# A change to a kernel

A Trainium2 kernel in raw Bass. Each change is traced through the code before it is run; then its result is given, and at the end why.

## The inputs

From the reference program:

~~~python
D_MODEL = 1024
BATCH = 1
SEQ = 2048
DEPTH = 2
CHUNK = 64
N_META = 16
Q_BLOCK = 128
N_MIXERS = 2
MLA_HEADS = 16
QK_NOPE = 64
QK_ROPE = 32
V_HEAD = 64
Q_LORA = 384
KV_LORA = 256
MLA_WIDTH = MLA_HEADS * V_HEAD
MLA_IN = Q_LORA + KV_LORA + QK_ROPE + MLA_WIDTH
ROPE_BASE = 10000.0
CONV_WIDTH = D_MODEL
CONV_K = 3
CONV_IN = 4 * CONV_WIDTH
DN_ALPHA = (2 * DEPTH) ** 0.25
DN_BETA = (8 * DEPTH) ** -0.25
N_MLA_LAYERS = (DEPTH + 1) // 2
N_CONV_LAYERS = DEPTH // 2
LN_EPS = 1e-5
RMS_EPS = 1e-6
NEG_INF = -1e30
kernel_name = 'chunked_mla_shortconv_deepnorm_trunk'
_drawn_inputs = setup_inputs
def setup_inputs(seed: int = 0) -> dict:
    key = jax.random.key(seed)
    ks = jax.random.split(key, 20)
    f32 = jnp.float32
    nrm = lambda k, shape, s: jax.random.normal(k, shape, f32) * s
    x = nrm(ks[0], (BATCH, SEQ, D_MODEL), 1.0)
    offset = jax.random.randint(ks[1], (BATCH, 1), 0, 8, dtype=jnp.int32) * CHUNK
    positions = (offset + jnp.arange(SEQ, dtype=jnp.int32)[None, :]).astype(jnp.int32)
    meta_tokens = nrm(ks[2], (N_META, D_MODEL), 1.0)
    ln_g = 1.0 + nrm(ks[3], (DEPTH, D_MODEL), 0.02)
    ln_b = nrm(ks[4], (DEPTH, D_MODEL), 0.02)
    mla_w_in = nrm(ks[5], (N_MLA_LAYERS, D_MODEL, MLA_IN), D_MODEL ** -0.5)
    mla_q_norm_g = 1.0 + nrm(ks[6], (N_MLA_LAYERS, Q_LORA), 0.02)
    mla_w_uq = nrm(ks[7], (N_MLA_LAYERS, Q_LORA, MLA_HEADS * (QK_NOPE + QK_ROPE)), Q_LORA ** -0.5)
    mla_kv_norm_g = 1.0 + nrm(ks[8], (N_MLA_LAYERS, KV_LORA), 0.02)
    mla_w_uk = nrm(ks[9], (N_MLA_LAYERS, KV_LORA, MLA_HEADS * QK_NOPE), KV_LORA ** -0.5)
    mla_w_uv = nrm(ks[10], (N_MLA_LAYERS, KV_LORA, MLA_HEADS * V_HEAD), KV_LORA ** -0.5 * DN_BETA)
    mla_w_o = nrm(ks[11], (N_MLA_LAYERS, MLA_WIDTH, D_MODEL), MLA_WIDTH ** -0.5 * DN_BETA)
    conv_w_in = nrm(ks[12], (N_CONV_LAYERS, D_MODEL, CONV_IN), D_MODEL ** -0.5)
    conv_w = nrm(ks[13], (N_CONV_LAYERS, CONV_K, CONV_WIDTH), CONV_K ** -0.5)
    conv_w_out = nrm(ks[14], (N_CONV_LAYERS, CONV_WIDTH, D_MODEL), CONV_WIDTH ** -0.5 * DN_BETA)
    return {'x': x, 'positions': positions, 'meta_tokens': meta_tokens,
            'ln_g': ln_g, 'ln_b': ln_b,
            'mla_w_in': mla_w_in, 'mla_q_norm_g': mla_q_norm_g, 'mla_w_uq': mla_w_uq,
            'mla_kv_norm_g': mla_kv_norm_g, 'mla_w_uk': mla_w_uk, 'mla_w_uv': mla_w_uv,
            'mla_w_o': mla_w_o,
            'conv_w_in': conv_w_in, 'conv_w': conv_w, 'conv_w_out': conv_w_out}
def setup_inputs(seed=0):
    import zlib
    import numpy as np
    out = dict(_drawn_inputs(seed))
    spreads = {}
    factors = {'meta_tokens': 8.0,
     'mla_w_in': 5.577,
     'mla_q_norm_g': 8.0,
     'mla_w_uq': 6.371,
     'mla_kv_norm_g': 8.0,
     'mla_w_uk': 6.791,
     'mla_w_uv': 5.574,
     'mla_w_o': 5.581}
    for name, (base, spread) in spreads.items():
        noise = np.random.default_rng([zlib.crc32(name.encode()), seed]).standard_normal(out[name].shape)
        drawn = base * np.exp(spread * noise) if base else spread * noise
        out[name] = __import__('jax').numpy.asarray(drawn.astype(out[name].dtype))
    for name, factor in factors.items():
        out[name] = (out[name] * factor).astype(out[name].dtype)
    return out
~~~

## The kernel

This version passes the check below. Parts that the changes do not touch are left out, as marked.

~~~python
import concourse.bass as bass
import numpy as np
from concourse import mybir
from collections import namedtuple
from contextlib import ExitStack
F32 = mybir.dt.float32
F32R = mybir.dt.float32r
I32 = mybir.dt.int32
ALU = mybir.AluOpType
ACT = mybir.ActivationFunctionType
AX = mybir.AxisListType.X
P = 128
D = 1024
KD = D // P
SEQ, META = 2048, 16
# ... lines 16 to 18 left out
HEADS, NOPE, ROPE, VH = 16, 64, 32, 64
PAIRS = HEADS // 2
QL, KVL = 384, 256
KQ, KKV = QL // P, KVL // P
# ... lines 23 to 27 left out
HALF = 512
NT = SEQ // P
# ... lines 30 to 43 left out
CA = 258
NCA = T // CA
# ... lines 46 to 52 left out
    tiles = [(0, META)] + [(META + P * b, P) for b in range(SEQ // P)]
    return [(t0, n) for t0, n in tiles if c * CA < t0 + n <= c * CA + CA]
def outputs_of(kind, g):
# ... lines 56 to 59 left out
    keys = [("k", m, None, "ACT" if m % 2 else "DVE") for m in range(PAIRS)]
    return keys + [("v", b, half, "ACT") for b in range(len(value_tiles(g))) for half in range(2)]
OUTS = [(kind, g) + o for kind, g in STEPS_P if kind != "p" for o in outputs_of(kind, g)]
# ... lines 63 to 65 left out
STAGE = 8
def stage_slots():
    slot, stores, after, at = [], [0] * STAGE, [], 0
    last, queries_stored = [None] * STAGE, []
    for o in OUTS:
        n = 2 if o[2] in "vr" else 1
        at = (at + n - 1) // n * n % STAGE
# ... lines 73 to 81 left out
        at = (at + n) % STAGE
    return slot, after, [16 * n for n in stores], queries_stored
SLOT, SLOT_AFTER, STORED, QUERIES_STORED = stage_slots()
W_BIG = [("x", m) for m in range(3)] + [("uk", k) for k in range(KKV)] + [("uv", k) for k in range(KKV)] + \
        [("x", m) for m in range(3, 8)]
PIECES = [(name, n, i % 2 * 2, 2) for i, (name, n) in enumerate(W_BIG)] + \
# ... lines 88 to 92 left out
    last, loads, free, value = [-1] * 4, [0] * 4, [], []
    for i, (_, _, q, n) in enumerate(PIECES):
# ... lines 95 to 111 left out
def load_queries(sp, raw, h, queries, semaphore, parts=range(3)):
    qn_d, qc_d, qs_d = queries
    at = 32 * (h % 4)
    of = qn_d[h // 2, 64 * (h % 2):64 * (h % 2) + 64, :], qc_d[h // 4, at:at + 32, :], qs_d[h // 4, at:at + 32, :]
    for n in parts:
        sp.dma_start(raw[(0, 64, 96)[n]:(64, 96, P)[n], :], of[n]).then_inc(semaphore, 16)
def load_values(sp, raw_v, h, v_d, semaphore, parts=range(3)):
    cols = slice(h * VH, h * VH + VH)
    blocks = raw_v.rearrange("p (b d) -> p b d", d=VH)
# ... lines 121 to 126 left out
def stage_p(nc, own, dram):
# ... lines 128 to 130 left out
    stored = own.stored
    with ExitStack() as ctx:
        sb = lambda n, s, d=F32: ctx.enter_context(nc.sbuf_tensor(n, s, d))
        sem = lambda n: ctx.enter_context(nc.semaphore(n))
# ... lines 135 to 137 left out
        banks = ctx.enter_context(nc.psum_tensor("p_banks", [P, 8, HALF], F32))
# ... lines 139 to 146 left out
        first_in, first_hi, first_split = (sem("p_first_" + n) for n in ("in", "hi", "split"))
# ... lines 148 to 168 left out
        def piece_to(i, lo):
            name, n, _, _ = PIECES[i]
# ... lines 171 to 175 left out
        def stage_of(r, rows=P):
            return stage[0:rows, SLOT[r] * CA:SLOT[r] * CA + (HALF if OUTS[r][2] == "v" else CA)]
        def bank_of(r, rows=P):
# ... lines 179 to 189 left out
        def _(sp):
            def load_piece(i):
                if PIECE_FREE[i]:
                    sp.wait_ge(w_split, PIECE_FREE[i])
                name, n, q, _ = PIECES[i]
# ... lines 195 to 201 left out
            def store(r):
                kind, g, what, m, half, _ = OUTS[r]
                sp.wait_ge(taken[TAKER[r]], TAKEN[r])
                if what == "v":
                    t0, rows = value_tiles(g)[m]
# ... lines 207 to 270 left out
        def _(pool):
# ... lines 272 to 283 left out
        def _(act):
# ... lines 285 to 315 left out
            def take(r):
                rows = rows_of(r)
# ... lines 318 to 322 left out
            def split_half_x0(n):
                act.wait_ge(x0_in[n], 16)
                nc.scalar.activation(x_hi[:, 0, 4 * n:4 * n + 4], x_raw[:, 4 * n:4 * n + 4, :], ACT.Copy).then_inc(xh_done, 1)
            def first_keys():
                act.wait_ge(first_in, FIRST_KEYS)
                act.wait_ge(made, OUTS_OF["o", LAST_P][-1] + 1)
                nc.scalar.activation(k_hi[:, 0, :], rot[:, :], ACT.Copy).then_inc(first_hi, 1)
                nc.scalar.activation(k_hi[64:P, 1, :], rot[64:P, :], ACT.Copy).then_inc(first_hi, 1)
            def first_queries():
                act.wait_ge(first_in, FIRST_KEYS + 48)
                nc.scalar.activation(q_hi[:, 0, :], rot[:, :], ACT.Copy).then_inc(first_hi, 1)
# ... lines 334 to 340 left out
            for kind, g in STEPS_P:
                if kind == "p":
                    if g == 0:
                        continue
                    if g == 1:
# ... lines 346 to 350 left out
                        for half in range(2):
                            for part in range(2):
                                nc.scalar.activation(rot[64 * part:64 * part + 32, half * HALF_T:half * HALF_T + HALF_T],
                                                     ang[64 * half + 32 * part:64 * half + 32 * part + 32, :], ACT.Sin).then_inc(sined, 1)
# ... lines 355 to 361 left out
                else:
# ... lines 363 to 366 left out
                    keys = g < NCA
# ... lines 368 to 390 left out
        def _(pe):
# ... lines 392 to 422 left out
            def make(r):
                kind, g, what, m, half, _ = OUTS[r]
                rows = rows_of(r)
# ... lines 426 to 433 left out
                elif what == "v":
                    t0, _ = value_tiles(g)[m]
# ... lines 436 to 472 left out
        def _(dve):
# ... lines 474 to 492 left out
            def keep_key():
                dve.wait_ge(proj, 3)
                dve.wait_ge(angle_step, 1)
                nc.vector.tensor_copy(kt, banks[:, 2, 0:CA]).then_inc(k_turned, 1)
# ... lines 497 to 511 left out
            def mean_taken(g):
                dve.wait_ge(mean, g + 1)
                nc.vector.tensor_scalar(ms, banks[:, 3, 0:CA], RMS_EPS, None, ALU.add).then_inc(ms_done, 1)
# ... lines 515 to 520 left out
            def normalise(g):
                n, first = tiles_of(g), 0 if g < NCA else KKV
# ... lines 523 to 528 left out
            def take(r):
                dve.wait_ge(made, r + 1)
                for s, n in SLOT_AFTER[r]:
                    dve.wait_ge(stored[s], n)
# ... lines 533 to 539 left out
            def split_half_x0(n):
                dve.wait_ge(xh_done, n + 1)
                part = slice(4 * n, 4 * n + 4)
                ins = nc.vector.tensor_tensor(x_lo[:, 0, part], x_raw[:, part, :], x_hi[:, 0, part].bitcast(F32), ALU.subtract)
                ins.then_inc(x_split, 1)
            def first_keys():
                dve.wait_ge(first_hi, 2)
                nc.vector.tensor_tensor(k_lo[:, 0, :], rot[:, :], k_hi[:, 0, :].bitcast(F32), ALU.subtract).then_inc(first_split, 1)
                nc.vector.tensor_tensor(k_lo[64:P, 1, :], rot[64:P, :], k_hi[64:P, 1, :].bitcast(F32), ALU.subtract).then_inc(first_split, 1)
            def first_queries():
                dve.wait_ge(first_hi, 3)
                nc.vector.tensor_tensor(q_lo[:, 0, :], rot[:, :], q_hi[:, 0, :].bitcast(F32), ALU.subtract).then_inc(first_split, 1)
# ... lines 552 to 560 left out
            for kind, g in STEPS_P:
# ... lines 562 to 602 left out
                if g >= NCA:
# ... lines 604 to 619 left out
                    continue
                first = 1
                for r in mine[0:first]:
# ... lines 623 to 625 left out
                for r in mine[first:first + 1]:
# ... lines 627 to 629 left out
                for r in mine[first + 1:first + 2]:
                    take(r)
                split_weights(extra[0:2])
                for r in mine[first + 2:first + 3]:
# ... lines 634 to 637 left out
                for r in mine[first + 3:first + 4]:
# ... lines 639 to 641 left out
                for r in mine[first + 4:]:
                    take(r)
PSLOTS = 14
Own = namedtuple("Own", "region big_hi big_lo rot work small w_raw x_raw stage means gains rope small_b raw_v o_b o_t p ident stored o_out r_out gate_out meta meta_in")
GROUND_P = 2 * P + KKV + KQ + 3
def own_memory(nc, ctx, outer, ident, ground, big_hi, big_lo):
    sb = lambda n, s, d=F32: ctx.enter_context(nc.sbuf_tensor(n, s, d))
    sem = lambda n: outer.enter_context(nc.semaphore(n))
    region = sb("region", [P, 8 * T], F32R)
    sizes = [T, 2 * KQ * CA, 6 * CA, 4 * HALF, KD * CA, STAGE * CA]
    arena = ground[:, 0:sum(sizes)]
    rot, work, small, w_raw, x_raw, stage = (arena[:, sum(sizes[:n]):sum(sizes[:n + 1])] for n in range(6))
    raw_v = work[:, 0:(NT + 1) * VH]
    o_b, o_t = (arena[:, at:at + 2 * P + META] for at in (T + (NT + 1) * VH, T + (NT + 1) * VH + 2 * P + META))
    p = arena[:, sum(sizes) - PSLOTS * HALF:].rearrange("p (a b) -> p a b", b=HALF)
    means, g_sb, rc = (ground[:, sum(sizes) + at:sum(sizes) + to] for at, to in ((0, 2 * P), (2 * P, 2 * P + KKV + KQ), (2 * P + KKV + KQ, GROUND_P)))
    return Own(region, big_hi, big_lo, rot, work, small, w_raw, x_raw, stage, means.rearrange("p (a c) -> p a c", c=P), g_sb, rc, ground[:, sum(sizes):], raw_v, o_b, o_t, p, ident,
               [sem(f"stored{i}") for i in range(STAGE)],
               [sem(f"o_out{i}") for i in range(2)], sem("r_out"), sem("gate_out"), work[:, 2 * P:2 * P + (KD + 3) * META].rearrange("p (a t) -> p a t", t=META), sem("meta_in"))
# ... lines 661 to 663 left out
UNIT_CHUNKS = [(2,), (2, 2), (3, 3), (2, 3, 3), (3, 3, 4), (3, 3, 3, 3), (3, 3, 4, 4), (3, 3, 3, 3, 4)]
UNITS = len(UNIT_CHUNKS)
RING, MAXCH = 5, 5
META_TILE = NT
# ... lines 668 to 679 left out
LAG = {"T": 9, "P": 6, "H": 6, "C": 1, "L": 10, "A": 2}
def blocks_of(u, x):
    b0 = sum(UNIT_CHUNKS[u][:x])
    return ([(0, META, 0)] if x == 0 else []) + [(META + P * b, P, b + 1) for b in range(b0, b0 + UNIT_CHUNKS[u][x])]
def tile_blocks(u, j, x):
    if j == META_TILE:
# ... lines 686 to 691 stand in the diff
    return (0, META) if j == META_TILE else (META + P * j, P)
def tile_columns(u, j):
    first = 2 * P if j == META_TILE else P * (j % 2)
    return slice(first, first + tile_tokens(j)[1])
def chunk_count(u, j):
    return 1 if j == META_TILE else len(UNIT_CHUNKS[u])
SCORES = [(h, u, j, x) for h in range(HEADS) for u in range(UNITS) for j in unit_tiles(u) for x in range(chunk_count(u, j))]
SCORE_AT = {s: n for n, s in enumerate(SCORES)}
PRODUCTS = [(h, u, x) for h in range(HEADS) for u in range(UNITS) for x in range(len(UNIT_CHUNKS[u]))]
# ... lines 701 to 706 stand in the diff
PRODUCTS_PER_HEAD = len(PRODUCTS) // HEADS
def same_parity(n):
    return n // 2 + 1 + (n // UNITS + 1 if n % 2 == 0 else 0)
def steps(order):
    count = {}
    lagging = [n < LAG.get(letter, 0) for i, letter in enumerate(order) for n in [order[:i].count(letter)]]
    first = [letter for letter, late in zip(order, lagging) if not late]
    last = [letter for letter, late in zip(order, lagging) if late]
    out = []
    for letter in first + list(order) * (HEADS - 1) + last:
# ... lines 717 to 725 left out
FIRST_STAGED = (PSLOTS * HALF - STAGE * CA) // HALF
def stage_b(nc, own, dram):
    k_d, v_d, queries, z_d, w_o, o_d, r_d, g_d = dram
    ident, wo_hi, wo_lo, raw, raw_v, p, o_b, o_t = own.ident, own.big_hi, own.big_lo, own.rot, own.raw_v, own.p, own.o_b, own.o_t
    stored = own.stored
    k_hi, k_lo, q_hi, q_lo = first_parts(own)
    raw_w = own.work[:, 0:D]
    with ExitStack() as ctx:
        sb = lambda n, s, d=F32: ctx.enter_context(nc.sbuf_tensor(n, s, d))
        sem = lambda n: ctx.enter_context(nc.semaphore(n))
        v = sb("b_v", [P, 2, NT + 1, 2 * VH], F32R)
        pt_hi, pt_lo = sb("b_pt_hi", [P, 2, 8 * P], F32R), sb("b_pt_lo", [P, 2, 8 * P], F32R)
        sizes = [2 * MAXCH, 8, 2 * (NT + 1) * MAXCH, 2 * (NT + 1), 1]
        cmax, nmax, csum, r_sb, zero = (own.small_b[:, sum(sizes[:i]):sum(sizes[:i + 1])] for i in range(5))
        cmax, r_sb = (a.rearrange("p (a b) -> p a b", a=2) for a in (cmax, r_sb))
        csum = csum.rearrange("p (a b c) -> p a b c", a=2, c=MAXCH)
        banks = ctx.enter_context(nc.psum_tensor("b_ring", [P, RING, HALF], F32))
        tb = ctx.enter_context(nc.psum_tensor("b_transposed", [P, 2, 4, P], F32))
        ob = ctx.enter_context(nc.psum_tensor("b_o_ps", [P, HALF], F32))
# ... lines 745 to 750 stand in the diff
        scores, m_done, exps = sem("b_scores"), sem("b_m_done"), sem("b_exps")
        t_done, pt_hi_done, pt_split, pv_done = sem("b_t_done"), sem("b_pt_hi_done"), sem("b_pt_split"), sem("b_pv_done")
        o_copied, o_done, o_out = sem("b_o_copied"), sem("b_o_done"), own.o_out
        r_done, r_out, dve_step = sem("b_r_done"), own.r_out, sem("b_dve_step")
        r_turned, r_copied = sem("b_r_turned"), sem("b_r_copied")
        r_t = own.work[0:NT + 1, 0:P]
        gate_in, weighted, gated, sums_set = (sem("b_" + n) for n in ("gate_in", "weighted", "gated", "sums_set"))
        gate_out = own.gate_out
        block = ctx.enter_context(nc.Block())
        raw_v_blocks = raw_v.rearrange("p (b d) -> p b d", d=VH)
        half = lambda n: slice(64 * (n % 2), 64 * (n % 2) + 64)
        unit_width = lambda n: 2 * P + META if n % UNITS == 0 else 2 * P
# ... lines 763 to 768 stand in the diff
        def _(sp):
            def next_keys(h):
                if h:
                    sp.wait_ge(q_split, h)
                if h >= 3:
                    sp.wait_ge(gate_out, 16 * (2 * h - 4))
                sp.dma_start(raw[0:64, :], k_d[(h + 1) // 2, 64 * ((h + 1) % 2):64 * ((h + 1) % 2) + 64, :]).then_inc(raw_in, 16)
            def next_queries(h, parts):
                sp.wait_ge(k_split, h + 1)
# ... lines 778 to 784 stand in the diff
                    sp.wait_ge(v_split, h)
                load_values(sp, raw_v, h + 1, v_d, raw_v_in, parts)
            def next_weights(h):
                sp.wait_ge(v_split, h + 1)
                sp.dma_start(raw_w, w_o[h]).then_inc(raw_v_in, 16)
            def output(n):
                h, u = n // UNITS, n % UNITS
                sp.wait_ge(o_done, n + 1)
                rows = o_d[h // 2, 64 * (h % 2):64 * (h % 2) + 64, :]
                t0 = META + 2 * P * u
                sp.dma_start(rows[:, t0:t0 + 2 * P], o_t[half(n), 0:2 * P]).then_inc(o_out[n % 2], 16)
                if u == 0:
                    sp.dma_start(rows[:, 0:META], o_t[half(n), 2 * P:]).then_inc(o_out[n % 2], 16)
            def sums(h):
                sp.wait_ge(r_done, h + 1)
                sp.dma_start(r_d[h:h + 1, META:T].rearrange("a (j p) -> p (a j)", p=P), r_sb[:, h % 2, 0:NT], allow_slow_non_contiguous=True).then_inc(r_out, 16)
                sp.dma_start(r_d[h:h + 1, 0:META].rearrange("a p -> p a"), r_sb[0:META, h % 2, NT:], allow_slow_non_contiguous=True).then_inc(r_out, 16)
            def last_sums():
                sp.wait_ge(r_copied, 1)
                sp.dma_start(r_d[HEADS - 1:HEADS, META:T].rearrange("a (j p) -> (a j) p", p=P), r_t[0:NT, :]).then_inc(r_out, 16)
                sp.dma_start(r_d[HEADS - 1:HEADS, 0:META], r_t[NT:NT + 1, 0:META]).then_inc(r_out, 16)
            def meta_tile():
                sp.wait_ge(gate_out, 16 * (2 * HEADS - 4))
                sp.dma_start(own.meta[:, 0:KD - 1], g_d[0:KD - 1, :, 0:META].rearrange("k p t -> p k t")).then_inc(own.meta_in, 16)
                sp.dma_start(own.meta[:, META_GATE], z_d[KD - 1, :, 0:META]).then_inc(own.meta_in, 16)
                for n in range(2):
                    sp.wait_ge(o_out[0], 16 * same_parity((HEADS - 1 - n) * UNITS))
                sp.dma_start(own.meta[:, META_LAST], o_d[KD - 1, :, 0:META]).then_inc(own.meta_in, 16)
            def meta_sums():
                sp.wait_ge(r_out, 32 * HEADS)
                for e in range(2):
                    sp.dma_start(own.meta[64 * e:64 * e + 64, META_SUMS], r_d[HEADS - 2 + e:HEADS - 1 + e, 0:META].to_broadcast([64, META])).then_inc(own.meta_in, 16)
            def ungated(m):
                pair = m // 4
                if m == 0:
                    for s in range(STAGE):
                        sp.wait_ge(stored[s], STORED[s])
                if m % 4 == 0:
                    sp.wait_ge(r_out, 32 * (2 * pair + 2))
                    sp.wait_ge(o_out[0], 16 * same_parity((2 * pair + 2) * UNITS - 2))
                    sp.wait_ge(o_out[1], 16 * same_parity((2 * pair + 2) * UNITS - 1))
                if m:
                    sp.wait_ge(gate_out, 16 * m)
                sp.wait_ge(q_split, min(m // 2 + 3, HEADS - 1))
                sp.dma_start(raw_gate[:, 0], o_d[pair, :, gate_cols(m)]).then_inc(gate_in, 16)
                sp.dma_start(raw_gate[:, 1], z_d[pair, :, gate_cols(m)]).then_inc(gate_in, 16)
                for e in range(2):
                    sp.dma_start(raw_gate[64 * e:64 * e + 64, 2], r_d[2 * pair + e:2 * pair + e + 1, gate_cols(m)].to_broadcast([64, GATE])).then_inc(gate_in, 16)
# ... lines 833 to 835 left out
            for h in range(HEADS):
                for u in range(UNITS):
                    if u == 0 and h + 1 < HEADS:
                        next_keys(h)
                    if u == 2 and h + 1 < HEADS:
                        next_queries(h, (0,))
                    if u == 3 and h + 1 < HEADS:
                        next_queries(h, (1, 2))
                        next_values(h, (0, 1))
                    if u == 4 and h + 1 < HEADS:
# ... lines 846 to 856 left out
                    if h == HEADS - 1 and u == UNITS - 1:
# ... lines 858 to 860 left out
                    output(h * UNITS + u)
# ... lines 862 to 864 left out
        def _(pool):
            nc.gpsimd.memset(zero[:, :], 0.0).then_inc(zero_set, 1)
            pool.wait_ge(zero_set, 1)
            nc.gpsimd.memset(csum[:, :, 0:META_TILE, :], 0.0).then_inc(sums_set, 1)
            nc.gpsimd.memset(csum[:, :, META_TILE, :], 0.25).then_inc(sums_set, 1)
# ... lines 870 to 874 left out
            none = zero[:, 0:1].to_broadcast([P, 2 * VH])
            for par in range(2):
                nc.gpsimd.tensor_tensor(v[:, par, 0, :], none, none, ALU.add).then_inc(sums_set, 1)
# ... lines 878 to 883 left out
            def split_keys(h):
# ... lines 885 to 887 left out
                hi_then(round_hi(nc, k_hi[0:64, h % 2, :], raw[0:64, :], zero[0:64, :]))
                nc.gpsimd.tensor_tensor(k_lo[0:64, h % 2, :], raw[0:64, :], k_hi[0:64, h % 2, :].bitcast(F32), ALU.subtract).then_inc(k_split, 1)
                pool.wait_ge(k_split, h)
            def split_queries(h):
                pool.wait_ge(raw_in, queries_loaded(h))
                hi_then(round_hi(nc, q_hi[:, h % 2, :], raw[:, :], zero))
                nc.gpsimd.tensor_tensor(q_lo[:, h % 2, :], raw[:, :], q_hi[:, h % 2, :].bitcast(F32), ALU.subtract).then_inc(q_split, 1)
                pool.wait_ge(q_split, h)
            def split_values(h):
                pool.wait_ge(raw_v_in, 48 * h + 16 * min(h - 1, WO_PIECES))
                if h >= 2:
                    pool.wait_ge(pv_done, PRODUCTS_PER_HEAD * (h - 1))
# ... lines 900 to 905 stand in the diff
                pool.wait_ge(raw_v_in, 48 * (k + 1) + 16 * (k + 1))
# ... lines 907 to 913 stand in the diff
                    split_queries(h + 1)
                    split_values(h + 1)
                if h >= 2:
                    gate(2 * h - 4)
                if h < WO_PIECES:
# ... lines 919 to 922 left out
        def _(act):
            act.wait_ge(sums_set, 4)
            nc.scalar.activation(v[:, 0, 1:, 0:VH], raw_v_blocks[:, 1:], ACT.Copy).then_inc(first_hi, 1)
            nc.scalar.activation(v[0:META, 0, 0, 0:VH], raw_v_blocks[0:META, 0], ACT.Copy).then_inc(first_hi, 1)
            for letter, n in SCALAR_STEPS:
                if letter == "E":
                    h, u, j, x = SCORES[n]
                    rows, w = tile_tokens(j)[1], sum(b[1] for b in tile_blocks(u, j, x))
                    tile = TILE_NUMBER[h, u, j]
                    if x == 0:
                        act.wait_ge(m_done, tile + 1)
                    if n == FIRST_STAGED:
                        for s in range(STAGE):
# ... lines 936 to 942 stand in the diff
                    if n == LAST_SUMS_AT:
                        act.wait_ge(r_turned, 1)
# ... lines 945 to 955 stand in the diff
                    nc.scalar.activation(o_b[half(n), 0:w], ob[64:P, 0:w], ACT.Copy).then_inc(o_copied, 1)
        @block.tensor
        def _(pe):
            pe.wait_ge(tb_set, 1)
            for letter, n in TENSOR_STEPS:
                if letter == "S":
                    h, u, j, x = SCORES[n]
                    if n and n % PER_HEAD == 0:
                        pe.wait_ge(q_split, h)
                    if n >= RING:
                        pe.wait_ge(exps, n - RING + 1)
                    t0, rows = tile_tokens(j)
                    blocks = tile_blocks(u, j, x)
                    k0, w = blocks[0][0], sum(b[1] for b in blocks)
                    split_matmul(nc, banks[0:rows, n % RING, 0:w], q_hi[:, h % 2, t0:t0 + rows], q_lo[:, h % 2, t0:t0 + rows],
                                 k_hi[:, h % 2, k0:k0 + w], k_lo[:, h % 2, k0:k0 + w], True, True).then_inc(scores, 1)
                elif letter == "T":
                    if n == LAST_SUMS_AT:
# ... lines 974 to 1009 stand in the diff
            steps = [0]
            def then(ins):
                steps[0] += 1
                ins.then_inc(dve_step, 1)
                dve.wait_ge(dve_step, steps[0])
            nc.vector.memset(tb[:, :, :, :], 0.0).then_inc(tb_set, 1)
# ... lines 1016 to 1021 stand in the diff
                    dve.wait_ge(r_out, 32 * (h - 1))
# ... lines 1023 to 1028 stand in the diff
                    if n % PER_HEAD == RING + 3 and h:
                        inverse_sums(h - 1)
                    rows, w, chunks = tile_tokens(j)[1], sum(b[1] for b in tile_blocks(u, j, x)), chunk_count(u, j)
                    tile, bank = TILE_NUMBER[h, u, j], banks[:, n % RING]
                    dve.wait_ge(scores, n + 1)
                    if x == chunks - 1 and j != META_TILE:
                        then(nc.vector.memset(bank[0:64, w - 64:w], MASKED))
                    top = nmax[0:rows, tile % 8:tile % 8 + 1] if chunks == 1 else cmax[0:rows, tile % 2, x:x + 1]
                    ins = nc.vector.tensor_reduce(top, bank[0:rows, 0:w], AX, ALU.max, negate=(chunks == 1))
                    if chunks == 1:
                        ins.then_inc(m_done, 1)
                    elif x == chunks - 1:
                        then(ins)
# ... lines 1042 to 1053 stand in the diff
                    w = unit_width(n)
                    dve.wait_ge(o_copied, n + 1)
                    if n >= 2:
                        dve.wait_ge(o_out[n % 2], 16 * same_parity(n - 2))
                    nc.vector.tensor_tensor(o_t[half(n), 0:w], ob[0:64, 0:w], o_b[half(n), 0:w], ALU.add).then_inc(o_done, 1)
NTC = TP // P
def half_stats(nc, y, stats, half):
    nc.vector.bn_stats(stats[:, 6 * half:6 * half + 6], y[:, half * HALF:half * HALF + HALF])
def row_variance(nc, dve, then, y, stats, var_done):
    dve.drain()
    then(nc.vector.bn_aggr(stats[:, 12:14], stats[:, 0:12]))
    nc.vector.tensor_scalar(stats[:, 14:15], stats[:, 13:14], LN_EPS, None, ALU.add).then_inc(var_done, 1)
def inverse_deviation(nc, dve, then, stats, rooted, root_count):
# ... lines 1067 to 1070 left out
    then(nc.vector.tensor_scalar(stats[:, 17:18], stats[:, 17:18], -0.5, 1.5, ALU.mult, ALU.add))
    then(nc.vector.tensor_tensor(stats[:, 16:17], stats[:, 16:17], stats[:, 17:18], ALU.mult))
def normalise_rows(nc, then, y, stats, gb, affined):
    then(nc.vector.scalar_tensor_tensor(y, y, stats[:, 12:13], gb[0], ALU.subtract, ALU.mult))
    nc.vector.scalar_tensor_tensor(y, y, stats[:, 16:17], gb[1], ALU.mult, ALU.add).then_inc(affined, 1)
# ... lines 1076 to 1078 left out
WD = 344
# ... lines 1080 to 1088 left out
MADE_AT = {nm: i + 1 for i, nm in enumerate(DORDER)}
FIRST_USE = [m for n, m in DORDER if n == 0]
FIRST_AT = {0: 7, 1: 4, 4: 3}
SECOND_AT = {j + 2: m for j, m in enumerate(FIRST_USE)}
next_of = lambda n: n + 1 if n and n + 1 < NPAIRS else None
WORDER = [(0, m) for m in FIRST_USE[:4]]
for i, (n, m) in enumerate(DORDER):
    in_order = ((0, FIRST_AT.get(i)), (1, SECOND_AT.get(i)), (next_of(n), m))
    WORDER += [(k, part) for k, part in in_order if k is not None and part is not None]
SUM_PART_AT = {1: 5, 5: 6, 6: 7, 7: 3}
rows_step = lambda p, j: MADE_AT[PER_PASS * p - 1, 1] + 2 * j
ROWS_AT = {rows_step(p, j): (p, m) for p in range(1, PASSES) for j, m in enumerate(FIRST_USE)}
W_AT = {nm: i + 1 for i, nm in enumerate(WORDER)}
W_SUM = {5: 0, 6: 1, 7: 2, 3: 3}
H_SUM = {5: 0, 6: 1, 7: 2, 4: 3}
GROUND = max(T + 2 * KQ * CA + 6 * CA + 4 * HALF + KD * CA + STAGE * CA + GROUND_P, KD * 2 * WD + 3 * KH * WD + 4 * KH * P)
# ... lines 1105 to 1123 left out
def stage_cde(nc, ident, ground, big, o_out, r_out, gate_out, meta, meta_in, dram):
    x_rows, og_d, o_d, z_d, r_d, ln, h_d, h_t_d, w_conv, taps_d, s_d, g_d, w_out, ln_e, out = dram
    wo_hi, wo_lo = (big[:, n * KD * D:(n + 1) * KD * D].rearrange("p (k c) -> p k c", c=D) for n in range(2))
    with ExitStack() as ctx:
        sb = lambda n, s, d=F32: ctx.enter_context(nc.sbuf_tensor(n, s, d))
        sem = lambda n: ctx.enter_context(nc.semaphore(n))
        part = lambda a, at, n: a[:, at:at + n]
        rows_first = sb("d_rows_first", [P, 4 * KH * WD], F32R)
        gt, g_tiles = sb("c_gt", [P, 4 * KD * P], F32R), sb("c_g", [P, 3 * KD * P], F32R)
        small, tiles = sb("c_small", [P, 9 * P]), sb("c_tiles", [P, 6 * D])
# ... lines 1134 to 1138 left out
        rows, y = ([part(tiles, (2 * i + n) * D, D) for i in range(3)] for n in range(2))
# ... lines 1140 to 1154 left out
        banks = ctx.enter_context(nc.psum_tensor("cd_banks", [P, 8, HALF], F32))
# ... lines 1156 to 1164 left out
        bank = lambda n, m: banks[:, BANK[m][n % 2], 0:WD]
# ... lines 1166 to 1193 left out
        first, second = slice(0, WD), slice(WD, 2 * WD)
# ... lines 1195 to 1207 left out
        def load_sums(queue, i):
            t0, n = tokens(i)
            for e in range(2):
                queue.dma_start(r_in[64 * e:64 * e + 64, i % 3, 0:n], r_d[HEADS - 2 + e:HEADS - 1 + e, t0:t0 + n].to_broadcast([64, n])).then_inc(g_loaded[i % 3], 16)
        @block.sync
        def _(sp):
            def load(i):
                t0, n = tokens(i)
                if i == 1:
                    sp.wait_ge(gate_out, 16 * (2 * HEADS - 4))
# ... lines 1218 to 1221 left out
                if i == 2:
                    sp.wait_ge(r_out, 32 * HEADS)
                if i >= 2:
                    load_sums(sp, i)
                if i == 1:
                    sp.wait_ge(o_out[0], 16 * same_parity(HEADS * UNITS - 2))
                    sp.wait_ge(o_out[1], 16 * same_parity(HEADS * UNITS - 3))
                if i == NTC - 2:
                    sp.wait_ge(o_out[1], 16 * same_parity(HEADS * UNITS - 1))
                sp.dma_start(last_in[:, i % 3, 0:n], o_d[KD - 1, :, t0:t0 + n]).then_inc(g_loaded[i % 3], 16)
            def load_rows(i):
# ... lines 1233 to 1235 left out
                sp.dma_start(rows[i % 3][0:n], x_rows[t0:t0 + n, :]).then_inc(rows_in[i % 3], 16)
# ... lines 1237 to 1265 left out
            sp.dma_start(gb_ln, ln.to_broadcast([P, 2, D])).then_inc(ln_in, 16)
# ... lines 1267 to 1340 left out
            sp.dma_start(e_gb, ln_e.to_broadcast([P, 2, D])).then_inc(e_ln_in, 16)
# ... lines 1342 to 1348 left out
            for half in range(2):
                cols = slice(half * HALF, half * HALF + HALF)
                sp.wait_ge(e_last_affined, half + 1)
                sp.dma_start(out[SEQ - P:SEQ, cols], e_y[:, 1, cols]).then_inc(e_rows_out[1], 16)
# ... lines 1353 to 1355 left out
        def _(act):
            def gate_hi(i):
# ... lines 1358 to 1361 left out
                nc.scalar.activation(gt_hi[:, i % 2, 0:KD - 1, 0:n], gated_raw(i)[:, :, 0:n], ACT.Copy).then_inc(gt_hi_done, 1)
                act.wait_ge(gated, i + 1)
                nc.scalar.activation(gt_hi[:, i % 2, KD - 1, 0:n], last_raw(i)[:, 0:n], ACT.Copy).then_inc(gt_hi_done, 1)
# ... lines 1365 to 1368 left out
            def turn(i):
# ... lines 1370 to 1372 left out
                for half in range(2):
                    act.wait_ge(th_done, 2 * i + half + 1)
                    nc.scalar.activation(ht[:, i % 2, 4 * half:4 * half + 4, 0:n],
                                         h_ps(i, half).rearrange("p (k t) -> p k t", t=P)[:, :, 0:n], ACT.Copy).then_inc(ht_done, 1)
                act.wait_ge(ht_done, 2 * i + 2)
                act.dma_start(h_t_d[:, :, at_row(i):at_row(i) + n].rearrange("k p t -> p k t"), ht[:, i % 2, :, 0:n]).then_inc(ht_out[i % 2], 16)
            def weights_hi(n, m):
# ... lines 1380 to 1387 left out
                nc.scalar.activation(w_hi[m], w_of(n, m), ACT.Copy).then_inc(w_hi_done, 1)
            def rows_hi(p, m):
# ... lines 1390 to 1401 left out
                nc.scalar.activation(h_hi[m], h_of(m), ACT.Copy).then_inc(h_hi_done, 1)
            def copy(n, m):
# ... lines 1404 to 1409 left out
                nc.scalar.activation(u[:, i], bank(n, m), ACT.Copy).then_inc(u_copied, 1)
# ... lines 1411 to 1495 left out
        def _(pe):
            def project(i):
                n = tokens(i)[1]
                pe.wait_ge(gt_split, 2 * i + 2)
                for half in range(2):
                    if i >= 2:
                        pe.wait_ge(y_done, 2 * (i - 2) + half + 1)
                    cols = slice(half * HALF, half * HALF + HALF)
# ... lines 1504 to 1507 left out
            def project_last(i):
                pe.wait_ge(gt_split, 2 * i + 2)
                pe.wait_ge(y_done, 2 * (i - 2) + 2)
                for k in range(KD):
                    for half in range(2):
                        cols = slice(half * HALF, half * HALF + HALF)
# ... lines 1514 to 1536 left out
            for n, m in DORDER:
# ... lines 1538 to 1557 left out
                for k in range(KH):
                    cols = slice(k * P, k * P + P)
# ... lines 1560 to 1580 left out
        def _(dve):
# ... lines 1582 to 1598 left out
            def residual(i):
# ... lines 1600 to 1604 left out
                for half in range(2):
                    cols = slice(half * HALF, half * HALF + HALF)
# ... lines 1607 to 1698 left out
            def later_norm(i, par, last=False):
# ... lines 1700 to 1707 left out
                for half in range(2):
                    cols = slice(half * HALF, half * HALF + HALF)
# ... lines 1710 to 1715 left out
                if last:
                    for half in range(2):
                        cols = slice(half * HALF, half * HALF + HALF)
# ... lines 1719 to 1811 left out
    for at in (0, 64):
# ... lines 1813 to 1835 left out
def program(nc, ins, out):
# ... lines 1837 to 1842 left out
    with ExitStack() as ctx:
        ident = ctx.enter_context(nc.sbuf_tensor("identity", [P, P], F32))
# ... lines 1845 to 1864 left out
~~~

## The check

Each version is built for the chip and then run in the instruction-level simulator with its race detector on. The run must end, and the outputs must be finite and agree with the reference within bounds. A version can fail by a data race, a semaphore race, a deadlock, NaN or inf, wrong values, a read of memory that it has not written, or a refusal by the build. The simulator fills memory that was never written with NaN and refuses most reads of bytes that still belong to an earlier tile. The race detector takes semaphore waits and drains, with what follows from them, as order. Queue order serves between TensorE's matmuls and transposes, except in the row-tile case below; on another engine it does not order a compute instruction's write after an earlier compute instruction's read, whatever the distance. It also counts as data races, when nothing orders them, two engines on one PSUM bank and 32-partition quadrant, reads included; two matmuls from different row tiles of one tiling mode into one bank and quadrant; and two Pool instructions in which different Q7 cores both read or both write the same 16 partitions, the cores being counted from each operand's start partition. A wait on an engine's compute instruction covers its earlier compute instructions. Most reads of SBUF or PSUM bytes last written under another tensor's name are refused, padding included.

## Change 1, to the kernel above

~~~diff
--- before.py
+++ after.py
@@ -686,6 +686,9 @@
         return blocks_of(u, 0)[:1]
     blocks = blocks_of(u, x)
     return blocks[:-1] if j % 2 == 0 and x == len(UNIT_CHUNKS[u]) - 1 else blocks
+def turned_blocks(u, j, x):
+    blocks = tile_blocks(u, j, x)
+    return blocks[1:] if x == 0 and j != META_TILE and j % 2 == 0 else blocks
 def unit_tiles(u):
     return ([META_TILE] if u == 0 else []) + [2 * u, 2 * u + 1]
 def tile_tokens(j):
@@ -701,6 +704,12 @@
 TURNED = [(SCORE_AT[h, u, j, x], g) for g, (h, u, x) in enumerate(PRODUCTS) for j in unit_tiles(u) if x < chunk_count(u, j)]
 TURNED_AT = {n: k for k, (n, _) in enumerate(TURNED)}
 LAST_TURNED = [max(k for k, (_, gg) in enumerate(TURNED) if gg == g) for g in range(len(PRODUCTS))]
+META_AT, META_COPIED = (0, 32), 32
+COPIES = [(SCORE_AT[h, u, 2 * u, 0], SCORE_AT[h, u, 2 * u + 1, 0]) for h in range(HEADS) for u in range(UNITS)]
+COPIES_AT = {max(TURNED_AT[odd] - 3, 0): n for n, (even, odd) in enumerate(COPIES)}
+COPY_OF = {even: n for n, (even, odd) in enumerate(COPIES)}
+def tile_first(j, x):
+    return META_COPIED if x == 0 and j != META_TILE and j % 2 else 0
 UNIT_ENDS = [g for g, (h, u, x) in enumerate(PRODUCTS) if x == len(UNIT_CHUNKS[u]) - 1]
 TILE_NUMBER = {t: n for n, t in enumerate((h, u, j) for h in range(HEADS) for u in range(UNITS) for j in unit_tiles(u))}
 PER_HEAD = len(SCORES) // HEADS
@@ -745,6 +754,7 @@
         raw_in, raw_v_in = sem("b_raw_in"), sem("b_raw_v_in")
         zero_set, tb_set = sem("b_zero_set"), sem("b_tb_set")
         first_hi, first_split, hi_done = sem("b_first_hi"), sem("b_first_split"), sem("b_hi_done")
+        v_again, meta_copied = sem("b_v_again"), sem("b_meta_copied")
         keys_loaded = lambda h: 64 * (h - 1) + 16
         queries_loaded = lambda h: 64 * h
         k_split, q_split, v_split, wo_split = sem("b_k_split"), sem("b_q_split"), sem("b_v_split"), sem("b_wo_split")
@@ -763,6 +773,9 @@
         def turned(pt, g, u, blocks):
             w = unit_width(u)
             return pt[:, g % 2, 0:blocks * w].rearrange("p (c q) -> p c q", q=w)
+        def turned_tile(pt, g, u, j, x):
+            first = len(tile_blocks(u, j, x)) - len(turned_blocks(u, j, x))
+            return turned(pt, g, u, len(tile_blocks(u, j, x)))[:, first:, tile_columns(u, j)]
         raw_gate = raw[:, :].rearrange("p (a t) -> p a t", t=GATE)
         gate_cols = lambda m: slice(m % 4 * GATE, m % 4 * GATE + GATE)
         @block.sync
@@ -778,7 +791,7 @@
                 load_queries(sp, raw, h + 1, queries, raw_in, parts)
             def next_values(h, parts):
                 if h == 0:
-                    sp.wait_ge(first_split, 2)
+                    sp.wait_ge(first_split, 3)
                 elif h <= WO_PIECES:
                     sp.wait_ge(wo_split, h)
                 else:
@@ -900,6 +913,8 @@
                 hi_then(nc.gpsimd.tensor_tensor(v[0:META, h % 2, 0, 0:VH], raw_v_blocks[0:META, 0], zero[0:META, 0:1].to_broadcast([META, VH]), ALU.add))
                 hi_then(round_hi(nc, v[:, h % 2, 1:, 0:VH], raw_v_blocks[:, 1:], zero))
                 hi_then(nc.gpsimd.tensor_tensor(v[0:META, h % 2, 0, VH:], raw_v_blocks[0:META, 0], v[0:META, h % 2, 0, 0:VH].bitcast(F32), ALU.subtract))
+                nc.gpsimd.tensor_tensor(v[32:32 + META, h % 2, 0, :], v[0:META, h % 2, 0, :].bitcast(F32), zero[0:META, 0:1].to_broadcast([META, 2 * VH]), ALU.add).then_inc(v_again, 1)
+                pool.wait_ge(v_again, h)
                 nc.gpsimd.tensor_tensor(v[:, h % 2, 1:, VH:], raw_v_blocks[:, 1:], v[:, h % 2, 1:, 0:VH].bitcast(F32), ALU.subtract).then_inc(v_split, 1)
                 pool.wait_ge(v_split, h)
             def split_weights(k):
@@ -907,7 +922,7 @@
                 hi_then(round_hi(nc, wo_hi[:, k], raw_w, zero))
                 nc.gpsimd.tensor_tensor(wo_lo[:, k], raw_w, wo_hi[:, k].bitcast(F32), ALU.subtract).then_inc(wo_split, 1)
                 pool.wait_ge(wo_split, k + 1)
-            pool.wait_ge(first_split, 2)
+            pool.wait_ge(first_split, 3)
             for h in range(HEADS):
                 if h + 1 < HEADS:
                     split_keys(h + 1)
@@ -936,7 +951,10 @@
                             act.wait_ge(stored[s], STORED[s])
                     if n >= PSLOTS:
                         act.wait_ge(t_done, TURNED_AT[n - PSLOTS] + 1)
-                    nc.scalar.activation(p[0:rows, n % PSLOTS, 0:w], banks[0:rows, n % RING, 0:w], ACT.Exp,
+                    if n - PSLOTS in COPY_OF:
+                        act.wait_ge(meta_copied, COPY_OF[n - PSLOTS] + 1)
+                    at = tile_first(j, x)
+                    nc.scalar.activation(p[0:rows, n % PSLOTS, at:at + w], banks[0:rows, n % RING, 0:w], ACT.Exp,
                                          bias=nmax[0:rows, tile % 8:tile % 8 + 1],
                                          accum_out=csum[0:rows, h % 2, j, x:x + 1]).then_inc(exps, 1)
                 elif letter == "H":
@@ -945,11 +963,11 @@
                         nc.scalar.activation(r_t, banks[0:NT + 1, 0, 0:P], ACT.Copy).then_inc(r_copied, 1)
                     s, g = TURNED[n]
                     _, u, j, x = SCORES[s]
-                    nb, rows = len(tile_blocks(u, j, x)), tile_tokens(j)[1]
+                    nb, rows = len(turned_blocks(u, j, x)), tile_tokens(j)[1]
                     act.wait_ge(t_done, n + 1)
                     if g >= 2:
                         act.wait_ge(pv_done, g - 1)
-                    nc.scalar.activation(turned(pt_hi, g, u, nb)[:, :, tile_columns(u, j)], tb[:, n % 2, 0:nb, 0:rows], ACT.Copy).then_inc(pt_hi_done, 1)
+                    nc.scalar.activation(turned_tile(pt_hi, g, u, j, x), tb[:, n % 2, 0:nb, 0:rows], ACT.Copy).then_inc(pt_hi_done, 1)
                 else:
                     w = unit_width(n)
                     act.wait_ge(pv_done, UNIT_ENDS[n] + 1)
@@ -974,36 +992,52 @@
                         pe.wait_ge(r_done, HEADS)
                         nc.tensor.transpose(banks[0:NT + 1, 0, 0:P], r_sb[:, (HEADS - 1) % 2, :], ident[:, :]).then_inc(r_turned, 1)
                     s, _ = TURNED[n]
-                    _, u, j, x = SCORES[s]
+                    h, u, j, x = SCORES[s]
                     rows = tile_tokens(j)[1]
                     pe.wait_ge(exps, s + 1)
                     if n >= 2:
                         pe.wait_ge(pt_split, n - 1)
-                    col = 0
-                    for c, (_, keys, _) in enumerate(tile_blocks(u, j, x)):
-                        last = nc.tensor.transpose(tb[0:keys, n % 2, c, 0:rows], p[0:rows, s % PSLOTS, col:col + keys], ident[0:rows, 0:rows])
+                    blocks = turned_blocks(u, j, x)
+                    col = META * (len(tile_blocks(u, j, x)) - len(blocks)) + tile_first(j, x)
+                    for c, (_, keys, vb) in enumerate(blocks):
+                        if vb == 0 and j != META_TILE:
+                            pe.wait_ge(meta_copied, UNITS * h + u + 1)
+                            last = nc.tensor.transpose(tb[0:META_COPIED + META, n % 2, c, 0:rows], p[:, s % PSLOTS, 0:META_COPIED + META], ident[:, :])
+                        else:
+                            last = nc.tensor.transpose(tb[0:keys, n % 2, c, 0:rows], p[0:rows, s % PSLOTS, col:col + keys], ident[0:rows, 0:rows])
                         col += keys
                     last.then_inc(t_done, 1)
                 else:
                     h, u, x = PRODUCTS[n]
                     if n % PRODUCTS_PER_HEAD == 0:
                         if h == 0:
-                            pe.wait_ge(first_split, 2)
+                            pe.wait_ge(first_split, 3)
                         else:
                             pe.wait_ge(v_split, h)
                     if x == 0 and n:
                         pe.wait_ge(o_done, h * UNITS + u)
                     blocks = blocks_of(u, x)
-                    part_of = lambda c: slice(P if n in UNIT_ENDS and c == len(blocks) - 1 else 0,
-                                              2 * P + META if blocks[c][1] == META and u == 0 else 2 * P)
+                    meta = blocks[0][2] == 0
+                    order = ([1, 0] + list(range(2, len(blocks)))) if meta else range(len(blocks))
+                    def products(pt, high):
+                        for c in order:
+                            vb = blocks[c][2]
+                            if vb:
+                                part = slice(P if n in UNIT_ENDS and c == len(blocks) - 1 else 0, 2 * P)
+                                last = nc.tensor.matmul(ob[:, part], v[:, h % 2, vb, :], turned(pt, n, u, len(blocks))[:, c, part],
+                                                        start=(high and x == 0 and c == 1), stop=(not high and n in UNIT_ENDS and c == len(blocks) - 1))
+                                continue
+                            for i, at in enumerate(META_AT):
+                                nc.tensor.matmul(ob[:, P * i:P * i + P], v[at:at + META, h % 2, 0, :], turned(pt, n, u, len(blocks))[at:at + META, 0, P:2 * P],
+                                                 start=False, stop=False)
+                            if u == 0:
+                                cols = tile_columns(u, META_TILE)
+                                nc.tensor.matmul(ob[:, cols], v[0:META, h % 2, 0, :], turned(pt, n, u, len(blocks))[0:META, 0, cols], start=high, stop=not high)
+                        return last
                     pe.wait_ge(pt_hi_done, LAST_TURNED[n] + 1)
-                    for c, (k0, keys, vb) in enumerate(blocks):
-                        nc.tensor.matmul(ob[:, part_of(c)], v[:, h % 2, vb, :], turned(pt_hi, n, u, len(blocks))[:, c, part_of(c)],
-                                         start=(x == 0 and c == 0), stop=False)
+                    products(pt_hi, True)
                     pe.wait_ge(pt_split, LAST_TURNED[n] + 1)
-                    for c, (k0, keys, vb) in enumerate(blocks):
-                        last = nc.tensor.matmul(ob[:, part_of(c)], v[:, h % 2, vb, :], turned(pt_lo, n, u, len(blocks))[:, c, part_of(c)],
-                                                start=False, stop=(n in UNIT_ENDS and c == len(blocks) - 1))
+                    last = products(pt_lo, False)
                     last.then_inc(pv_done, 1)
         @block.vector
         def _(dve):
@@ -1016,6 +1050,8 @@
             dve.wait_ge(first_hi, 2)
             nc.vector.tensor_tensor(v[:, 0, 1:, VH:], raw_v_blocks[:, 1:], v[:, 0, 1:, 0:VH].bitcast(F32), ALU.subtract).then_inc(first_split, 1)
             nc.vector.tensor_tensor(v[0:META, 0, 0, VH:], raw_v_blocks[0:META, 0], v[0:META, 0, 0, 0:VH].bitcast(F32), ALU.subtract).then_inc(first_split, 1)
+            dve.wait_ge(first_split, 2)
+            nc.vector.tensor_copy(v[32:32 + META, 0, 0, :], v[0:META, 0, 0, :].bitcast(F32)).then_inc(first_split, 1)
             def inverse_sums(h):
                 dve.wait_ge(exps, PER_HEAD * (h + 1))
                 if h >= 2:
@@ -1023,6 +1059,15 @@
                 nc.vector.reduce_sum(r_sb[:, h % 2, 0:NT], csum[:, h % 2, 0:NT, :], axis=AX)
                 then(nc.vector.reduce_sum(r_sb[:, h % 2, NT:], csum[:, h % 2, NT:, 0:1], axis=AX))
                 nc.vector.reciprocal(r_sb[:, h % 2, :], r_sb[:, h % 2, :]).then_inc(r_done, 1)
+            def copy_meta(k):
+                even, odd = COPIES[k]
+                dve.wait_ge(exps, even + 1)
+                if FIRST_STAGED <= odd < PSLOTS:
+                    for s in range(STAGE):
+                        dve.wait_ge(stored[s], STORED[s])
+                if odd >= PSLOTS:
+                    dve.wait_ge(t_done, TURNED_AT[odd - PSLOTS] + 1)
+                nc.vector.tensor_copy(p[:, odd % PSLOTS, 0:META_COPIED], p[:, even % PSLOTS, 0:META_COPIED]).then_inc(meta_copied, 1)
             for letter, n in VECTOR_STEPS:
                 if letter == "M":
                     h, u, j, x = SCORES[n]
@@ -1042,12 +1087,14 @@
                         nc.vector.tensor_reduce(nmax[0:rows, tile % 8:tile % 8 + 1], cmax[0:rows, tile % 2, 0:chunks], AX, ALU.max,
                                                 negate=True).then_inc(m_done, 1)
                 elif letter == "L":
+                    if n in COPIES_AT:
+                        copy_meta(COPIES_AT[n])
                     if n == len(TURNED) - SUMS_BEFORE:
                         inverse_sums(HEADS - 1)
                     s, g = TURNED[n]
                     _, u, j, x = SCORES[s]
-                    nb, rows = len(tile_blocks(u, j, x)), tile_tokens(j)[1]
-                    hi, lo = (turned(pt, g, u, nb)[:, :, tile_columns(u, j)] for pt in (pt_hi, pt_lo))
+                    nb, rows = len(turned_blocks(u, j, x)), tile_tokens(j)[1]
+                    hi, lo = (turned_tile(pt, g, u, j, x) for pt in (pt_hi, pt_lo))
                     dve.wait_ge(pt_hi_done, n + 1)
                     nc.vector.tensor_tensor(lo, tb[:, n % 2, 0:nb, 0:rows], hi.bitcast(F32), ALU.subtract).then_inc(pt_split, 1)
                 else:
~~~

### Trace

1. Hunks in order.
- `turned_blocks` drops the meta block from an even tile's x=0 transposes.
- `META_AT`, `COPIES`, `COPIES_AT`, `COPY_OF` and `tile_first` are new. An odd tile's x=0 scores now start at column 32 of its `p` slot.
- Semaphores `v_again` and `meta_copied` are new, and so is the helper `turned_tile`.
- Waits on `first_split` go from 2 to 3 on SP, Pool and PE.
- Pool's value split copies `v[0:16, par, 0, :]` to `v[32:48, par, 0, :]`.
- ACT Exp writes at offset `at` and waits on `meta_copied` when a slot is reused. Its H step copies through `turned_tile`.
- PE T transposes a 48-column meta strip for odd tiles.
- PE products are rewritten: order [1, 0, 2, ...], with two 16-row meta matmuls plus one for the meta queries, all into `ob`.
- DVE gains the first copy to `v[32:48]`, `copy_meta`, and `turned_tile` in L.

2. Sizes. Does `at + w` fit in a 512-column slot? The widest x=0 chunk has three blocks, so w = 16 + 384 = 400 and the end is 432. For `pt`, four blocks of 256 make 1024 = `8 * P`; unit 0 uses 3 × 272 = 816. Both fit.

3. Layout for unit 0. `UNIT_CHUNKS[0]` is (2,). The blocks are meta (vb 0), vb 1 and vb 2. The even tile's `tile_blocks` are meta and vb 1; its turned list is vb 1 alone, with `col` = 16 + 0. `turned_tile` begins at block 1, columns 0:128. The odd tile has all three blocks with `col` = 0 + 32; after the meta block `col` = 48, which is where Exp put vb 1. The meta tile writes block 0, columns 256:272. The indices agree.

4. Is the odd strip written before it is read? `p[:, s % PSLOTS, 0:META_COPIED + META]` takes columns 0:32 from `copy_meta` and 32:48 from Exp. PE waits for `exps` and for `meta_copied, UNITS * h + u + 1`. The even source is at least 16 + 128 = 144 columns wide, so its first 32 exist. After the transpose, rows 0:16 hold the even tile's meta weights and rows 32:48 the odd tile's. Rows 48:128 of `tb` hold the memset or older transposes, and the meta matmuls do not read them.

5. Slot reuse. Can `copy_meta` overwrite columns that an earlier transpose still needs? It waits for `t_done, TURNED_AT[odd - PSLOTS] + 1`. FIRST_STAGED = (7168 − 2064) // 512 = 9, and odd slots 9 to 13 wait for `stored`. Exp waits for `meta_copied` before it replaces an even source. The earlier read of a slot by DVE itself is normally covered by the `then` waits in the M steps.

6. Could `copy_meta` hang? In unit 0 the turned order is meta 0, even 1, odd 2, so the copy sits at L step max(-1, 0) = 0; unit 1's odd is 4, so its key is 1. No keys collide. For turned index k, the T step needs `pt_split` k − 1, which is L step k − 2, and the copy precedes that at k − 3. Whether the M step of the even tile comes earlier depends on the `steps` lines left out; nothing printed shows a cycle.

7. The copies of `v`. On DVE the copy follows `dve.wait_ge(first_split, 2)` and makes the third increment; each raised wait asks for 3. On Pool the source and destination start at partitions 0 and 32. The new copy increments `v_again`, and Pool waits for h before the last `v` instruction. That instruction's `v_split` completion covers the copy for PE. `hi_then` is only partly visible; its users suggest a wait, but its body is left out.

8. Row positions in products. For h=0, u=0, x=0, the hi pass issues c=1 with K=128 and start, then:
`for i, at in enumerate(META_AT): nc.tensor.matmul(ob[:, P * i:P * i + P], v[at:at + META, h % 2, 0, :], turned(...)[at:at + META, 0, P:2 * P], start=False, stop=False)`.
The first matmul has operands at partitions 0:16, the second at 32:48. The Trainium skill's TensorE page says the row position follows the start partition of the SBUF operands, in strips of 32. So these are two matmuls of one shape (16 rows, 128 output columns) at row tiles 0 and 32.

9. Do they share a PSUM bank and quadrant? `ob` is one tensor `[P, HALF]` of 512 fp32, one 2 KiB bank. Each output names all 128 partitions, so all four quadrants are shared. Columns 0:128 and 128:256 differ, but the Trainium skill's PSUM page states that two TensorE writes from different row tiles of one tiling mode into one bank × quadrant raise the collision, and asks for bank × quadrant guarding, not address.

10. Does something order them? No `wait_ge` stands between the two, and neither increments a semaphore. Queue order does not serve across row tiles. The pair recurs in the lo pass and at every unit's x=0. For u=0 the third matmul, back at `v[0:META]`, meets the one at 32 in the same way. Nothing in the printed lines closes this, so two unordered writers meet in `ob`.

11. Accumulation. The u=0 matmul into `ob[:, 256:272]` has `start=high`, true in the hi pass. A start clears the written bits of the entire bank in the quadrants it writes, after c=1 and the meta products have set those of columns 0:256. The next c=2 at 128:256 with start false then overwrites the odd queries' partial sum. In the lo pass c=1 overwrites columns 0:128, dropping the even queries' hi sums. These values would be wrong by more than rounding. This is a second, independent fault.

12. Weighing. Both faults occur on every schedule, in the first product of head 0. The row-tile conflict needs no comparison and is met by the race detector during the run, at `META_AT = (0, 32)` into `ob`; the `start=high` matmul would come after. No build refusal shows: bases 0 and 32 are legal row positions, and the copies are single-input. The forecast is a data race on the `ob` bank, with wrong values as the second choice.

Verdict before the run: it fails with a data race (chance of passing: 3 in 100).

### Result

The version failed with a data race.

~~~text
PsumBankConflict: PSUM bank conflict (core 0): PE WRITE(b_o_ps) and the earlier PE WRITE(b_o_ps) both use PSUM bank 7, partitions 0-31, and nothing orders them: the earlier instruction is PE instruction #4243 and engine PE is only synchronized with PE instructions through #4227. PSUM collision: two Tensor Engine matmuls from different row tiles (stationary operands at SBUF partitions 0 and 32, tiling mode 32x128) write the same PSUM bank quadrant (partitions 0-127 and 0-127) without ordering. The PE array runs different row tiles of one tiling mode concurrently; on trn2 this is NRT error 1004 (PSUM_COLLISION) at 4 or more fp32 columns per matmul and silently wrong sums at 1-2 columns.
Prior Instruction I-13107 :  PE Matmult out=[dt.float32@b_o_ps_set:[[512, 128], [1, 128]]] in=[dt.float32r@b_pt_hi_set+128:[[2048, 16], [1, 128]], dt.float32r@b_v_set:[[4352, 16], [1, 128]]] start_tensor_calc=False stop_tensor_calc=False tile_size=(32, 128) tile_position=(0, 0) 
Current Instruction I-13108 :  PE Matmult out=[dt.float32@b_o_ps_set+128:[[512, 128], [1, 128]]] in=[dt.float32r@b_pt_hi_set+65664:[[2048, 16], [1, 128]], dt.float32r@b_v_set+139264:[[4352, 16], [1, 128]]] start_tensor_calc=False stop_tensor_calc=False tile_size=(32, 128) tile_position=(32, 0) 
~~~

## Trying a fix

Steps 8 to 10 found it: I-13107 and I-13108 are the `META_AT` pair, stationary at partitions 0 and 32, both writing `b_o_ps` in bank 7. A completion wait can separate them; no bank is spare. Step 11's `start=high` needs mending too.

~~~diff
--- before.py
+++ after.py
@@ -755,5 +755,5 @@
         zero_set, tb_set = sem("b_zero_set"), sem("b_tb_set")
         first_hi, first_split, hi_done = sem("b_first_hi"), sem("b_first_split"), sem("b_hi_done")
-        v_again, meta_copied = sem("b_v_again"), sem("b_meta_copied")
+        v_again, meta_copied, row_done = sem("b_v_again"), sem("b_meta_copied"), sem("b_row_done")
         keys_loaded = lambda h: 64 * (h - 1) + 16
         queries_loaded = lambda h: 64 * h
@@ -976,4 +976,9 @@
         def _(pe):
             pe.wait_ge(tb_set, 1)
+            row_steps = [0]
+            def row_then(ins):
+                row_steps[0] += 1
+                ins.then_inc(row_done, 1)
+                pe.wait_ge(row_done, row_steps[0])
             for letter, n in TENSOR_STEPS:
                 if letter == "S":
@@ -1029,9 +1034,9 @@
                                 continue
                             for i, at in enumerate(META_AT):
-                                nc.tensor.matmul(ob[:, P * i:P * i + P], v[at:at + META, h % 2, 0, :], turned(pt, n, u, len(blocks))[at:at + META, 0, P:2 * P],
-                                                 start=False, stop=False)
+                                row_then(nc.tensor.matmul(ob[:, P * i:P * i + P], v[at:at + META, h % 2, 0, :], turned(pt, n, u, len(blocks))[at:at + META, 0, P:2 * P],
+                                                          start=False, stop=False))
                             if u == 0:
                                 cols = tile_columns(u, META_TILE)
-                                nc.tensor.matmul(ob[:, cols], v[0:META, h % 2, 0, :], turned(pt, n, u, len(blocks))[0:META, 0, cols], start=high, stop=not high)
+                                row_then(nc.tensor.matmul(ob[:, cols], v[0:META, h % 2, 0, :], turned(pt, n, u, len(blocks))[0:META, 0, cols], start=False, stop=False))
                         return last
                     pe.wait_ge(pt_hi_done, LAST_TURNED[n] + 1)
~~~

Each 16-row product now completes before the next PE instruction, so no two row tiles meet in `ob`, in either pass. Each increment of `row_done` follows the preceding wait. The start at `c == 1` clears the whole bank, so columns 256:272 are overwritten in the high pass and added to in the low one. The remaining risks are the extra semaphore and a fault in `copy_meta` or the left-out schedule that the race hid. A pass is likely. Chance of passing: 83 in 100.

The patched version passed the check.

The run confirms that the waits remove the conflict and that the outputs agree with `start=False`; it was not run on a chip. The patch cures the fault. It gives up the overlap of the row-0 and row-32 products, which step 8 places at separate row tiles. Some order is more than needed: the wait after the meta-query product, and, where `u` is not 0, the wait after the low pass's row-32 product. Where `u` is 0 the meta-query product follows at row 0, so the wait after the row-32 product is needed in both passes. No run tested the `start=False` edit alone.

## Why change 1 failed

The rule is in the check's text and the Trainium skill's PSUM page: matmuls from different row tiles of one tiling mode may not write one bank and quadrant unordered, whatever the columns. Before the change every product into `ob` took all 128 partitions of `v`, so no row-tile pair existed.

On a chip this would do harm: the PSUM page measures error 1004 at four or more columns, and these have 128 (not run on a chip).

The trace in hindsight. Steps 8 to 10 decided it.

Step 12 is false in "the copies are single-input": the Pool copy is a `tensor_tensor` of `v` and `zero`, two inputs; only the DVE copies have one.

Recounted and right: 432 columns, 1024 and 816 in `pt`, `FIRST_STAGED` = 9, copy keys 0 and 1.

Step 11's second fault holds by the code and the PSUM page. No run showed it: the failing version stopped at the race, and the patched version issues that matmul with `start=False`.

Steps 6 and 7 rested on left-out lines, `steps` and `hi_then`. The patched version keeps the change's copies and their waits, and it ended in the simulator without a deadlock or race. Step 5's "normally covered" was not traced through.

To carry over. When a change makes matmuls of one tiling mode take their contraction rows from different row tiles, check whether they write one PSUM bank and quadrant, and look for a completion wait between them; disjoint columns and TensorE queue order do not help.
